# A change to a kernel

A Trainium2 kernel in raw Bass. Each change is traced through the code before it is run; then its result is given, and at the end why.

## The inputs

From the reference program:

~~~python
D_MODEL = 1024
BATCH = 1
SEQ = 4096
DEPTH = 1
N_MEM = 256
D_MIX = D_MODEL
D_GLA = D_MIX // 2
GLA_HEADS = 4
GLA_DK = (D_GLA // 2) // GLA_HEADS
GLA_DV = D_GLA // GLA_HEADS
GLA_RANK = 16
GLA_NORMALIZER = 16.0
CHUNK = 64
D_POOL = D_MIX // 4
POOL_WINDOWS = (2, 4, 8, 16)
POOL_GROUP = D_POOL // len(POOL_WINDOWS)
D_MEM = D_MIX - D_GLA - D_POOL
MEM_HEADS = 4
MEM_DH = D_MEM // MEM_HEADS
EPS = 1e-6
SPLIT_SIZES = (
    GLA_HEADS * GLA_DK,
    GLA_HEADS * GLA_DK,
    D_GLA,
    GLA_RANK,
    D_GLA,
    D_POOL,
    D_POOL,
    D_MEM,
    D_MEM,
)
D_IN = int(sum(SPLIT_SIZES))
SPLIT_IDX = [int(i) for i in np.cumsum(SPLIT_SIZES)[:-1]]
kernel_name = "hybrid_gla_pool_memxattn_block"
_drawn_inputs = setup_inputs
def setup_inputs(seed: int = 0) -> dict:
    key = jax.random.key(seed)
    ks = jax.random.split(key, 14)
    f = jnp.float32
    return {
        "x": jax.random.normal(ks[0], (BATCH, SEQ, D_MODEL), f),
        "mem": jax.random.normal(ks[1], (BATCH, N_MEM, D_MODEL), f),
        "norm_g": 1.0 + 0.02 * jax.random.normal(ks[2], (D_MODEL,), f),
        "w_in": jax.random.normal(ks[3], (D_MODEL, D_IN), f) * D_MODEL ** -0.5,
        "w_gk_up": jax.random.normal(ks[4], (GLA_RANK, GLA_HEADS * GLA_DK), f) * GLA_RANK ** -0.5,
        "b_gk": 0.01 * jax.random.normal(ks[5], (GLA_HEADS * GLA_DK,), f),
        "gla_norm_g": 1.0 + 0.02 * jax.random.normal(ks[6], (GLA_DV,), f),
        "pool_w": jax.random.normal(ks[7], (len(POOL_WINDOWS), POOL_GROUP, POOL_GROUP), f) * POOL_GROUP ** -0.5,
        "pool_scale": 1.0 + 0.02 * jax.random.normal(ks[8], (D_POOL,), f),
        "mem_norm_g": 1.0 + 0.02 * jax.random.normal(ks[9], (D_MODEL,), f),
        "w_mem_kv": jax.random.normal(ks[10], (D_MODEL, 2 * D_MEM), f) * D_MODEL ** -0.5,
        "w_out": jax.random.normal(ks[11], (D_MIX, D_MODEL), f) * D_MIX ** -0.5,
        "final_g": 1.0 + 0.02 * jax.random.normal(ks[12], (D_MODEL,), f),
    }
def setup_inputs(seed=0):
    import zlib
    import numpy as np
    out = dict(_drawn_inputs(seed))
    spreads = {}
    factors = {'norm_g': 3.26,
     'b_gk': 52.401,
     'gla_norm_g': 194.51,
     'pool_scale': 110.64,
     'mem_norm_g': 63.144,
     'final_g': 24.219}
    for name, (base, spread) in spreads.items():
        noise = np.random.default_rng([zlib.crc32(name.encode()), seed]).standard_normal(out[name].shape)
        drawn = base * np.exp(spread * noise) if base else spread * noise
        out[name] = __import__('jax').numpy.asarray(drawn.astype(out[name].dtype))
    for name, factor in factors.items():
        out[name] = (out[name] * factor).astype(out[name].dtype)
    return out
~~~

## The kernel

This version passes the check below. Parts that the changes do not touch are left out, as marked.

~~~python
from contextlib import ExitStack
import numpy as np
import concourse.bass as bass
from concourse import mybir
ALU = mybir.AluOpType
ACT = mybir.ActivationFunctionType
AX = mybir.AxisListType
F32 = mybir.dt.float32
F16 = mybir.dt.float16
I32 = mybir.dt.int32
BF16 = mybir.dt.bfloat16
P = 128
D = 1024
KT = D // P
TB = 256
NT = TB // P
CHUNK = 64
# ... lines 18 to 20 left out
DV = 128
RANK = 16
NPAIR = HEADS // 2
NMEM = 256
MT = NMEM // P
HALO = 16
EPS = 1e-6
# ... lines 28 to 41 left out
O_X, O_XS, O_MIX, O_T, O_U, O_QB = 0, 8192, 24576, 32768, 41216, 43392
O_KD, O_KE, O_V, O_GATE, O_MHL = 47488, 49536, 51584, 55680, 63872
O_KAB, O_ST, O_S, O_Y, O_QM, O_SG, O_TP, O_END = 72064, 76160, 80256, 85376, 89472, 91520, 95616, 103808
QK, GV, UM, GG, PM = range(5)
# ... lines 46 to 49 left out
WO_SLOT = ((7, 0, 1, 2), (6, 3, 4, 5))
# ... lines 51 to 76 left out
def x_base(n):
    if isinstance(n, int) and n <= WHOLE:
        return 2 * n
    return XPARTS * n - 4 * WHOLE
# ... lines 81 to 86 left out
def hybrid_block(nc, xt, x, memt, w_qk, w_v, w_qm, w_g, w_p, w_ut, w_gk_up, vecs, pool_w, counts, w_mem, w_out,
                 final_g, out):
    NB = xt.shape[0]
    ctx = ExitStack()
    with ctx:
        def sb(name, shape, dt):
            return ctx.enter_context(nc.sbuf_tensor(name, shape, dt))
        def sem(name):
            return ctx.enter_context(nc.semaphore(name))
        wres = sb("wres", [P, 2 * NPROD, 2 * 4 * 256], F16)
        wv = sb("wv", [P, 2, KT, 512], F16)
        ring = sb("ring", [P, SLOTS, 2 * 4 * 256], F16)
        wlr = sb("wlr", [P, KT, 2 * RANK], F16)
# ... lines 100 to 105 left out
        fg = sb("fg", [P, D], F32)
# ... lines 107 to 111 left out
        eps = sb("eps", [P, 2], F32)
        sca = sb("sca", [P, 88], F32)
# ... lines 114 to 116 left out
        psum_p = sb("psum_p", [P, 8], F32)
        rsum = sb("rsum", [P, 8], F32)
        wmx = sb("wmx", [P, KT], F32)
        small = sb("small", [P, 16], F32)
# ... lines 121 to 126 stand in the diff
            ap = arena[:, off // 4:(off + size) // 4]
            if dt != F32:
                ap = ap.bitcast(dt)
            if len(shape) == 2:
                ap = ap.rearrange("p (a b) -> p a b", b=shape[1])
            if len(shape) == 3:
                ap = ap.rearrange("p (a b c) -> p a b c", b=shape[1], c=shape[2])
            if len(shape) == 4:
                ap = ap.rearrange("p (a b c d) -> p a b c d", b=shape[1], c=shape[2], d=shape[3])
            return ap
        gg_d = nc.dram_tensor("gate_parts", (P, NPROD + 1, 2048), F16).ap()
        pm_d = nc.dram_tensor("side_parts", (P, NPROD + 1, 2048), F16).ap()
        fold_d = nc.dram_tensor("fold_parts", (P, KT, 256), F32).ap()
        wo_d = nc.dram_tensor("out_parts", (P, 2, 4, 2, 2, 512), F16).ap()
        xb = view(O_X, [KT, TB], F32)
        xs = view(O_XS, [2, 2, 4, 512], F16)
        mixed = view(O_MIX, [KT, TB], F32)
        sq = view(O_MIX, [KT, TB], F32)
        ta = view(O_T, [2, TB], F32)
        tm = view(O_T + 2048, [2, TB], F32)
        tb = view(O_T + 4096, [2, TB], F32)
        te = view(O_T + 6144, [2, TB], F32)
        lrs = view(O_KE, [TB], F32)
# ... lines 150 to 155 stand in the diff
        qb = view(O_QB, [NPAIR, 2, TB], F32)
        kd = view(O_KD, [NPAIR, TB], F32)
        ke = view(O_KE, [NPAIR, TB], F32)
        osq = [view(o, [2, TB], F32) for o in (O_KD, O_KE)]
        v = view(O_V, [NT, 512], F32)
        gate = view(O_GATE, [KT, TB], F32)
        mhl = view(O_MHL, [2, KT, TB], F16)
        pt = view(O_XS + 8192, [NPAIR, 8, TB], F16)
        ket = view(O_KAB, [NT, HEADS, DK], F32)
        sT = view(O_ST, [NT, 2 * NPAIR, P], F32)
        S = view(O_S, [NC + 1, NPAIR, P], F32)
        yb = view(O_Y, [D], F32)
# ... lines 168 to 172 left out
        shadow = view(O_SG, [D], BF16)
        rqk = view(O_KAB, [KT, 512 + RANK], F32)
        rv = view(O_GATE, [KT, 512], F32)
        free16 = wres[:, 4:8, :].rearrange("p s c -> p (s c)")
        rum = free16.bitcast(F32).rearrange("p (k c) -> p k c", k=KT)
# ... lines 178 to 181 left out
        memb = rf[:, 0:2048].rearrange("p (k m) -> p k m", k=KT)
        wmraw = rf[:, 2048:6144].rearrange("p (k m) -> p k m", k=KT)
        wut = rf[:, 6144:8192].rearrange("p (k m) -> p k m", k=KT)
# ... lines 185 to 208 left out
        wo = [[ring[:, s, :].rearrange("p (r k c) -> p r k c", r=2, k=2) for s in half] for half in WO_SLOT]
# ... lines 210 to 240 left out
        bank = [ctx.enter_context(nc.psum_tensor(f"bank{i}", [P, 512], F32)) for i in range(8)]
# ... lines 242 to 249 left out
        def col(n):
            return sca[:, n:n + 1]
        sw, iw, sc_in = sca[:, 0:5], sca[:, 8:13], sca[:, 16:21]
        s_o, i_o, s_m, i_m, sc_q, sc_out, e_tmp, m_tmp = (col(n) for n in range(24, 32))
        s_vk, i_vk, e_vk, m_vk = (sca[:, n:n + 2] for n in (32, 34, 36, 38))
# ... lines 255 to 261 stand in the diff
                 GG: (sc_in[:, GG:GG + 1], sc_in[:, GG:GG + 1]), PM: (sc_in[:, PM:PM + 1], sc_in[:, PM:PM + 1])}
        c_out = {QK: (qtmp, kd), UM: (ub[:, :, HALO:], qtmp), GG: (gate[:, 0:2, :], gate[:, 2:4, :]),
                 PM: (gate[:, 4:6, :], gate[:, 6:8, :])}
        d_vec, d_late, d_up, d_mem, d_wut, d_x, d_res, d_store = (
            sem(n) for n in ("d_vec", "d_late", "d_up", "d_mem", "d_wut", "d_x", "d_res", "d_store"))
        d_slot = [sem(f"d_slot{s}") for s in range(SLOTS)]
        d_kept, d_fold, d_fg, d_new, d_new0, d_raw = (
            sem(n) for n in ("d_kept", "d_fold", "d_fg", "d_new", "d_new0", "d_raw"))
        d_tile = [sem(f"d_tile{n}") for n in range(STAGES + 1)]
        d_wot = [sem(f"d_wot{n}") for n in range(4)]
        d_wqk, d_wv, d_wqm, d_wg, d_wp = (sem(n) for n in ("d_wqk", "d_wv", "d_wqm", "d_wg", "d_wp"))
        built, ident_ok, zeroed, kept, mem_sq, mem_sum, mem_ms, mem_rs, mem_n = (
            sem(n) for n in ("built", "ident_ok", "zeroed", "kept", "mem_sq", "mem_sum", "mem_ms", "mem_rs",
                             "mem_n"))
        mem_kv, fold_done, fold_out = (sem(n) for n in ("mem_kv", "fold_done", "fold_out"))
        max_in, w_sq, w_tot, tops, o_sq2 = (sem(n) for n in ("max_in", "w_sq", "w_tot", "tops", "o_sq2"))
        g_ready, w_scaled, kv_scaled, o_scaled = (sem(n) for n in ("g_ready", "w_scaled", "kv_scaled", "o_scaled"))
        hi_vk, lo_vk, hi_o, lo_o, hi_wv, lo_wv, hi_lr, lo_lr = (
            sem(n) for n in ("hi_vk", "lo_vk", "hi_o", "lo_o", "hi_wv", "lo_wv", "hi_lr", "lo_lr"))
        hi_c, lo_c, cb_ok = (sem(n) for n in ("hi_c", "lo_c", "cb_ok"))
        pe_f = {QK: sem("pe_qk"), UM: sem("pe_um"), GG: sem("pe_gg"), PM: sem("pe_pm")}
        cp = {QK: sem("cp_qk"), UM: sem("cp_um"), GG: sem("cp_gg"), PM: sem("cp_pm")}
        ad = {QK: sem("ad_qk"), UM: sem("ad_um"), GG: sem("ad_gg"), PM: sem("ad_pm")}
        qm_hi, qm_lo = (sem(n) for n in ("qm_hi", "qm_lo"))
        pe_lr, pe_logit, pe_v, pe_out, pe_ket, pe_sc, pe_ms, pe_st, pe_rb = (
            sem(n) for n in ("pe_lr", "pe_logit", "pe_v", "pe_out", "pe_ket", "pe_sc", "pe_ms", "pe_st", "pe_rb"))
        pe_pt, pe_o, pe_msq, pe_pv = (sem(n) for n in ("pe_pt", "pe_o", "pe_msq", "pe_pv"))
        lr_out, sp_ok, ex_ok, v_out, gate_out, y_nm, x_sq = (
            sem(n) for n in ("lr_out", "sp_ok", "ex_ok", "v_out", "gate_out", "y_nm", "x_sq"))
        ket_out, p_exp, p_hi, rb_st, x_hi, o_sq, o_st, m_hi = (
            sem(n) for n in ("ket_out", "p_exp", "p_hi", "rb_st", "x_hi", "o_sq", "o_st", "m_hi"))
        z_ok, gk_ok, b_ok, bl_ok, q_ok, dec_ok, kd_ok, ke_ok, pooled, y_add, y_ok = (
            sem(n) for n in ("z_ok", "gk_ok", "b_ok", "bl_ok", "q_ok", "dec_ok", "kd_ok", "ke_ok", "pooled",
                             "y_add", "y_ok"))
        sT_ok, max_ok, nmax_ok, rs_ok, s_ok, pt_out, xn_ok, og_ok, mix_g, mix_m, mix_p, mmax_ok, m_lo = (
            sem(n) for n in ("sT_ok", "max_ok", "nmax_ok", "rs_ok", "s_ok", "pt_out", "xn_ok", "og_ok",
                             "mix_g", "mix_m", "mix_p", "mmax_ok", "m_lo"))
# ... lines 299 to 304 stand in the diff
            step(1, False, True, False)
            step(2, False, False, False)
            step(3, False, False, False)
            with eng.Fori(WHOLE, NB - 1) as i:
                step(i, False, False, False)
            step(NB - 1, False, False, True)
            tail(NB)
        def is_whole(i):
            return isinstance(i, int) and i < WHOLE
        def makes_gates(i):
            return isinstance(i, int) and i == WHOLE - 2
        def makes_queries(i):
            return isinstance(i, int) and i == WHOLE - 1
# ... lines 318 to 326 left out
        def _(sp):
# ... lines 328 to 384 left out
            def residual(j, t):
                if isinstance(j, int) and j == 0 and t == 0:
                    sp.wait_ge(lo_o, KT)
                else:
                    sp.wait_ge(d_store, (j * NT + t) * 16)
                sp.dma_start(yb, x[bass.ds(j * TB + t * P, P), :]).then_inc(d_res, 16)
            def store(j, t):
                sp.wait_ge(y_ok, j * NT + t + 1)
                sp.dma_start(out[bass.ds(j * TB + t * P, P), :], yb).then_inc(d_store, 16)
            def step(i, first, second, last):
                if not last:
                    sp.wait_ge(x_hi, x_base(i + 1))
# ... lines 397 to 402 stand in the diff
                    sp.wait_ge(lo_wv, 2)
                    sp.wait_ge(lo_c, LATER[QK] + 4)
                    sp.wait_ge(lo_lr, 1)
                    for n in range(STAGES):
# ... lines 407 to 414 left out
                    for n in range(2 * STAGES, KT):
# ... lines 416 to 419 left out
                if is_whole(i):
                    if second:
                        for k in range(KT):
# ... lines 423 to 443 left out
                else:
# ... lines 445 to 448 left out
                    residual(i - 1, 0)
# ... lines 450 to 457 left out
                store(i - 1, 0)
                residual(i - 1, 1)
                if second or makes_gates(i):
                    sp.wait_ge(pe_out, 4 * i - 1)
                    whole_in(GG, gg_d, (0, 1, 2))
                    whole_in(PM, pm_d, (3,))
                    sp.wait_ge(pe_out, 4 * i)
                    whole_in(GG, gg_d, (3,))
                    whole_in(PM, pm_d, (0, 1, 2))
                elif not last:
                    sp.wait_ge(pe_out, 4 * i - 1)
                    gates_in((0, 1, 2))
                    sides_in((0,))
                    sp.wait_ge(pe_out, 4 * i)
# ... lines 472 to 481 stand in the diff
            def rms_sum(n):
                pe.wait_ge(sq_add, 3 * (n + 1))
                nc.tensor.matmul(bank[3][:, 0:TB], ones[:, :], sq[:, 0, :], start=True, stop=True).then_inc(pe_rb, 1)
            def total(g):
                pe.wait_ge(w_sq, 2 * (g + 1))
                nc.tensor.matmul(all_w[g], ones[:, :], w_top[:, 2 * g:2 * g + 1], start=True, stop=False)
                nc.tensor.matmul(all_w[g], ones[:, :], w_top[:, 2 * g + 1:2 * g + 2], start=False,
# ... lines 489 to 492 left out
            def memory_kv():
                pe.wait_ge(d_mem, 32)
                pe.wait_ge(mem_n, KT)
                for j in range(2):
                    for k in range(KT):
                        mm = nc.tensor.matmul(bank[6][:, j * NMEM:(j + 1) * NMEM], wmraw[:, k, j * P:(j + 1) * P],
                                              memb[:, k, :], start=k == 0, stop=k == KT - 1)
                mm.then_inc(mem_kv, 1)
                pe.wait_ge(lr_out, 1)
                rms_sum(1)
                for j in range(MT):
                    for k in range(KT):
                        mm = nc.tensor.matmul(bank[7][:, j * 256:(j + 1) * 256], memb[:, k, j * P:(j + 1) * P],
                                              wmraw[:, k, 256:512], start=k == 0, stop=k == KT - 1)
                mm.then_inc(mem_kv, 1)
            def fold_pool():
                pe.wait_ge(d_wut, 16)
                pe.wait_ge(d_up, 32)
                for n in range(KT // 2):
                    if n >= 2:
                        pe.wait_ge(fold_out, n - 1)
                    for k in (2 * n, 2 * n + 1):
                        for g in range(2):
                            mm = nc.tensor.matmul(bank[4 + 2 * (n % 2)][:, (k % 2) * 256 + g * P:(k % 2) * 256 + g * P + P],
# ... lines 517 to 523 left out
            def split(ap, tiles, parts):
                last = (tiles - 1, 2)
                for k in range(tiles):
                    for n, (a, b) in enumerate(((0, 0), (0, 1), (1, 0))):
                        lhs, rhs = parts(k, a, b)
                        mm = nc.tensor.matmul(ap, lhs, rhs, start=k == 0 and n == 0, stop=(k, n) == last)
                return mm
            def whole(i, g, row, b):
                for j in range(2):
                    ap = bank[b][:, j * TB:(j + 1) * TB]
                    for k in range(KT):
# ... lines 535 to 540 left out
                        for n, (p, r) in enumerate(((0, 0), (0, 1), (1, 0))):
                            mm = nc.tensor.matmul(ap, whole_parts[g][c][:, p, k % 4, j * P:(j + 1) * P],
# ... lines 543 to 545 left out
            def product(i, g, c, b, name):
# ... lines 547 to 556 left out
                for j in range(2):
                    ap = region(g, name)[:, j * P:(j + 1) * P]
                    for k in range(4):
                        for n, (p, r) in enumerate(((0, 0), (0, 1), (1, 0))):
                            mm = nc.tensor.matmul(ap, w[:, p, k, j * P:(j + 1) * P], x_part(r, b)[:, k, :],
# ... lines 562 to 564 left out
            def phase(i, g, n):
# ... lines 566 to 570 left out
                for c, b, name in PHASES[n]:
                    mm = product(i, g, c, b, name)
# ... lines 573 to 576 left out
            def out_proj(j, n, arrived=None):
                t, h = n // 2, n % 2
                if n == 0:
                    pe.wait_ge(m_hi, j + 1)
                    pe.wait_ge(m_lo, j + 1)
                if n >= 2:
                    pe.wait_ge(y_add, 4 * j + n + 3)
                if arrived is not None and t == 0:
                    for s in WO_SLOT[h]:
                        pe.wait_ge(d_slot[s], 16 * loads("out", arrived, s))
                split(bank[h][:, :], KT, lambda k, p, r: (mhl[:, p, k, t * P:(t + 1) * P],
                                                          wo[h][k // 2][:, r, k % 2, :])).then_inc(pe_out, 1)
# ... lines 589 to 591 left out
            def bank_free(i, first, b):
                if first:
                    return
                pe.wait_ge(y_add, 4 * i - 1 + b)
            def step(i, first, second, last):
# ... lines 597 to 717 left out
                for t in range(NT):
                    for p in range(NPAIR):
                        n = t * NPAIR + p
                        for odd in range(2):
                            for h in range(2):
                                r = slice(64 * h, 64 * h + 64)
                                c = slice((2 * t + odd) * CHUNK, (2 * t + odd + 1) * CHUNK)
                                mm = nc.tensor.matmul(bank[6 + h][64 * odd:64 * odd + 64, n * CHUNK:(n + 1) * CHUNK],
# ... lines 726 to 728 left out
                def mem_scores(n):
# ... lines 730 to 736 left out
                    for h in range(2):
                        for r in range(2):
                            mm = nc.tensor.matmul(bank[b][:, h * NMEM:(h + 1) * NMEM], qst[:, p, h, t * P:(t + 1) * P],
                                                  kst[:, p, h, r, :], start=r == 0, stop=r == 1)
                    mm.then_inc(pe_ms, 1)
                def states(t):
                    for p in range(NPAIR):
                        for odd in range(2):
                            for e in range(2):
                                rows, h = slice(64 * odd, 64 * odd + 64), 2 * p + e
                                n = t * NPAIR + p
                                mm = nc.tensor.matmul(bank[5 - odd][64 * e:64 * e + 64, n * DV:(n + 1) * DV],
# ... lines 749 to 751 left out
                def turn_p(n, b):
                    pe.wait_ge(p_hi, 4 * i + n + 1)
                    pe.wait_ge(p_lo, 4 * i + n + 1)
                    for h in range(2):
                        for m in range(MT):
                            for r in range(2):
                                j = (h * MT + m) * 2 + r
                                mm = nc.tensor.transpose(b16[b][:, j * P:(j + 1) * P],
                                                         phl[n % 2][:, r, h, m * P:(m + 1) * P], ident16[:, :])
                    mm.then_inc(pe_pt, 1)
                def head_out(p, b):
# ... lines 763 to 769 left out
                    for c in range(NC):
                        mm = nc.tensor.matmul(o3[:, :, c * CHUNK:(c + 1) * CHUNK], S[:, c, p, :],
# ... lines 772 to 818 left out
                for p in range(NPAIR):
                    for m in range(MT):
                        for n, (a, b) in enumerate(((0, 0), (0, 1), (1, 0))):
                            for h in range(2):
                                c = (2 * p + h) * 64
                                mm = nc.tensor.matmul(bank[2][64 * h:64 * h + 64, p * TB:(p + 1) * TB],
                                                      vm[:, a, m, c:c + 64], pt[:, p, (h * MT + m) * 2 + b, :],
                                                      start=m == 0 and n == 0, stop=m == MT - 1 and n == 2)
                mm.then_inc(pe_pv, 1)
                if last:
                    head_ms(0)
                    head_ms(1)
                    quarter(3)
                else:
                    quarter(3)
                    head_ms(0)
# ... lines 835 to 844 stand in the diff
        @block.scalar
        def _(act):
            act.dma_start(vec[:, 0:26], vecs).then_inc(d_vec, 16)
            act.dma_start(pwb, pool_w).then_inc(d_up, 16)
# ... lines 849 to 851 left out
            def mem_squares():
                act.wait_ge(d_mem, 32)
                act.wait_ge(xn_ok, 2)
                nc.scalar.activation(msq, memb, ACT.Square).then_inc(mem_sq, 1)
            def mem_rstd():
                act.wait_ge(mem_ms, 1)
                nc.scalar.activation(rmem, bank[2][:, 0:NMEM], ACT.Ln, bias=eps[:, 0:1],
                                     scale=1.0 / D).then_inc(mem_rs, 1)
                act.wait_ge(mem_rs, 1)
                nc.scalar.activation(rmem, rmem, ACT.Exp, scale=-0.5).then_inc(mem_rs, 1)
            def sum_squares(g, count):
# ... lines 863 to 866 left out
                for h in range(2):
                    if h:
                        act.wait_ge(w_sq, 2 * g + 1)
                    nc.scalar.activation(shade[g], ap[h], ACT.Square,
                                         accum_out=w_top[:, 2 * g + h:2 * g + h + 1]).then_inc(w_sq, 1)
            def squares(n):
                act.wait_ge(d_x, 16 * (n + 1))
                nc.scalar.activation(sq, xb, ACT.Square).then_inc(x_sq, 1)
# ... lines 875 to 895 left out
            def weights_hi(g, chunks):
                act.wait_ge(w_scaled, g + 1)
                for c in chunks:
                    nc.scalar.activation(whole_parts[g][c][:, 0, :, :], block_of(g, c // 2, c % 2), ACT.Copy,
                                         scale=sw[:, g:g + 1]).then_inc(hi_c, 1)
# ... lines 901 to 918 left out
            def values_hi():
                act.wait_ge(kv_scaled, 1)
                nc.scalar.activation(vm[:, 0, :, :], vraw, ACT.Copy, scale=s_v).then_inc(hi_vk, 1)
                for h in range(2):
                    r = slice(64 * h, 64 * h + 64)
                    for half in range(2):
                        nc.scalar.activation(kst[64 * half:64 * half + 64, :, h, 0, :], kraw[r, :, :], ACT.Copy,
                                             scale=s_k[r, :]).then_inc(hi_vk, 1)
# ... lines 927 to 932 left out
            def tile_square(k):
# ... lines 934 to 936 left out
                nc.scalar.activation(shadow, stage[k % STAGES], ACT.Square, scale=o_gain[:, k:k + 1],
                                     accum_out=wmx[:, k:k + 1]).then_inc(o_sq2, 1)
            def out_hi(k):
# ... lines 940 to 945 left out
                nc.scalar.activation(wot[k % 4][:, :, 0, :], stage[n].rearrange("p (h c) -> p h c", h=2),
                                     ACT.Copy, scale=o_gain[:, k:k + 1]).then_inc(hi_o, 1)
            def early_copies(i, g):
                act.wait_ge(pe_f[g], 3 * i + 1)
                nc.scalar.activation(tp[LANE[g]][0], region3(g, "a"), ACT.Copy, scale=scale[g][0]).then_inc(cp[g], 1)
                nc.scalar.activation(tp[LANE[g]][1], region3(g, "b"), ACT.Copy, scale=scale[g][1]).then_inc(cp[g], 1)
            def second_copy(i, g):
                act.wait_ge(pe_f[g], 3 * i + 2)
                nc.scalar.activation(tp[LANE[g]][2], region3(g, "a"), ACT.Copy, scale=scale[g][0]).then_inc(cp[g], 1)
            def third_copy(i, g):
                act.wait_ge(pe_f[g], 3 * i + 3)
                nc.scalar.activation(tp[LANE[g]][0], region3(g, "a"), ACT.Copy, scale=scale[g][1]).then_inc(cp[g], 1)
# ... lines 958 to 960 left out
            x_plain(0)
            act.wait_ge(w_scaled, QK + 1)
            nc.scalar.activation(wlr[:, :, 0:RANK], rqk[:, :, 512:], ACT.Copy, scale=sw[:, QK:QK + 1]).then_inc(hi_lr, 1)
            weights_hi(QK, range(4))
# ... lines 965 to 972 stand in the diff
            def norm_y(j, t):
                act.wait_ge(y_add, 4 * (j + 1) + 2 * t + 2)
                act.wait_ge(pe_ms, 4 * (j + 1))
                nc.scalar.activation(junk, yb, ACT.Square, accum_out=ysum[:, 0:1]).then_inc(y_nm, 1)
                act.wait_ge(y_nm, 6 * j + 3 * t + 1)
                nc.scalar.activation(yr[:, 1:2], ysum[:, 0:1], ACT.Ln, bias=eps[:, 0:1],
                                     scale=1.0 / D).then_inc(y_nm, 1)
                act.wait_ge(y_nm, 6 * j + 3 * t + 2)
                nc.scalar.activation(yr[:, 0:1], yr[:, 1:2], ACT.Exp, scale=-0.5).then_inc(y_nm, 1)
            def step(i, first, second, last):
# ... lines 983 to 985 left out
                nc.scalar.activation(lrs[:, :], bank[3][:, 0:TB], ACT.Copy,
                                     scale=sc_in[:, QK:QK + 1]).then_inc(lr_out, 1)
                if not first and not second:
                    norm_y(i - 2, 1)
# ... lines 990 to 993 left out
                elif is_whole(i):
# ... lines 995 to 1040 left out
                def v_copy(t):
# ... lines 1042 to 1046 left out
                    nc.scalar.activation(v[:, t, :], bank[t][:, :], ACT.Copy,
                                         scale=sc_in[:, GV:GV + 1]).then_inc(v_out, 1)
# ... lines 1049 to 1151 left out
                def p_exp_of(n):
                    act.wait_ge(max_ok, 4 * i + n + 1)
                    nc.scalar.activation(nm[:, 2 * n:2 * n + 2], mx[:, 2 * n:2 * n + 2], ACT.Copy,
                                         scale=sc_neg).then_inc(nmax_ok, 1)
# ... lines 1156 to 1162 left out
                    for h in range(2):
                        a = nc.scalar.activation(pr[n % 2][:, h, :], bank[2 + n % 2][:, h * 256:(h + 1) * 256], ACT.Exp,
                                                 bias=nm[:, 2 * n + h:2 * n + h + 1], scale=sc_ms,
                                                 accum_out=psum_p[:, 2 * n + h:2 * n + h + 1])
                    a.then_inc(p_exp, 1)
                def p_hi_of(n):
# ... lines 1169 to 1171 left out
                    for h in range(2):
                        a = nc.scalar.activation(phl[n % 2][:, 0, h, :], pr[n % 2][:, h, :], ACT.Copy,
                                                 scale=rsum[:, 2 * n + h:2 * n + h + 1])
                    a.then_inc(p_hi, 1)
                def raw_gate(n):
                    if first:
# ... lines 1178 to 1181 left out
                        nc.scalar.activation(whole_out[g][n % 2], row_of(0, g, n % 2), ACT.Copy,
                                             scale=scale[g][n % 2]).then_inc(cp[g] if n % 2 == 0 else ad[g], 4)
# ... lines 1184 to 1203 left out
                if not first:
                    norm_y(i - 1, 0)
# ... lines 1206 to 1211 left out
                for p, b in ((0, 5), (1, 4)):
                    act.wait_ge(pe_o, 2 * i + p + 1)
                    nc.scalar.activation(osq[p], bank[b][:, :].rearrange("p (a t) -> p a t", a=2),
                                         ACT.Square).then_inc(o_sq, 1)
                if first:
                    tile_square(5)
                if not last and not is_whole(i + 1):
                    x_mixed(i + 1, SG3)
                    x_mixed(i + 1, SG1)
                for p in range(NPAIR):
                    act.wait_ge(pe_msq, 2 * i + p + 1)
                    nc.scalar.activation(osq[p], bank[6 + p][:, :].rearrange("p (a t) -> p a t", a=2), ACT.Ln,
                                         bias=eps[:, 0:1], scale=1.0 / DV).then_inc(o_st, 1)
                    act.wait_ge(o_st, 4 * i + 2 * p + 1)
                    nc.scalar.activation(osq[p], osq[p], ACT.Exp, scale=-0.5).then_inc(o_st, 1)
                if first:
                    act.wait_ge(cp[PM], 4)
                    silu(1, PM)
                    nc.scalar.preload_act_table_set(EXP_LN)
# ... lines 1231 to 1242 stand in the diff
            nc.vector.memset(keep[:, :], 1.0).then_inc(kept, 1)
            dve.wait_ge(kept, 1)
            nc.vector.memset(keep[:, 0:TB:CHUNK], 0.0).then_inc(kept, 1)
            steps = [0]
# ... lines 1247 to 1250 left out
            def exponents(src, s, inv, m_tmp=m_tmp, e_tmp=e_tmp):
                after(nc.vector.tensor_scalar(m_tmp, src, TINY, None, ALU.max))
                after(nc.vector.tensor_scalar(e_tmp.bitcast(I32), m_tmp.bitcast(I32), EXP_MASK, None, ALU.bitwise_and))
                nc.vector.tensor_scalar(s.bitcast(I32), e_tmp.bitcast(I32), -1.0, SCALE_FIELD, ALU.mult, ALU.add)
                after(nc.vector.tensor_scalar(inv.bitcast(I32), e_tmp.bitcast(I32), INV_FIELD, None, ALU.add))
            def root_exponents(src, s, inv, m_tmp=m_tmp, e_tmp=e_tmp):
# ... lines 1257 to 1259 left out
                nc.vector.tensor_scalar(s.bitcast(I32), e_tmp.bitcast(I32), -1.0, ROOT_SCALE, ALU.mult, ALU.add)
                after(nc.vector.tensor_scalar(inv.bitcast(I32), e_tmp.bitcast(I32), ROOT_INV, None, ALU.add))
            def weights_scale(g):
                c = slice(g, g + 1)
                dve.wait_ge(w_tot, TOTAL[g])
                root_exponents(all_w[g], sw[:, c], iw[:, c], m_w[:, c], e_w[:, c])
                nc.vector.tensor_scalar(sc_in[:, c], iw[:, c], sc_x, None, ALU.mult).then_inc(w_scaled, 1)
            def weights_lo(g, chunks):
                for c in chunks:
                    dve.wait_ge(hi_c, LATER[g] + c + 1)
                    w = whole_parts[g][c]
                    nc.vector.scalar_tensor_tensor(w[:, 1, :, :], block_of(g, c // 2, c % 2), sw[:, g:g + 1],
                                                   w[:, 0, :, :], ALU.mult, ALU.subtract).then_inc(lo_c, 1)
# ... lines 1273 to 1302 left out
            def add_2(i, g):
# ... lines 1304 to 1306 left out
                nc.vector.scalar_tensor_tensor(cut(c_out[g][1], 0), region3(g, "d"), scale[g][1], tp[LANE[g]][0],
                                               ALU.mult, ALU.add).then_inc(ad[g], 1)
            def fold_rows(n0, signal):
                for n, half in enumerate((4, 2, 1)):
                    if n:
                        dve.wait_ge(signal, n0 + n)
                    nc.vector.tensor_tensor(sq[:, 0:half, :], sq[:, 0:half, :], sq[:, half:2 * half, :],
                                            ALU.add).then_inc(signal, 1)
            def normalise(n):
                dve.wait_ge(rb_st, 2 * n + 2)
                for k in range(KT):
                    a = nc.vector.scalar_tensor_tensor(xb[:, k, :], xb[:, k, :], gx[:, k:k + 1], sq[:, 1, :],
                                                       ALU.mult, ALU.mult)
                    if k % (KT // 2) == KT // 2 - 1:
                        a.then_inc(xn_ok, 1)
            dve.wait_ge(d_vec, 16)
            nc.vector.tensor_reduce(g_top, g_in, AX.X, ALU.max, apply_absolute_value=True).then_inc(tops, 1)
# ... lines 1324 to 1331 left out
            weights_scale(QK)
            dve.wait_ge(hi_lr, 1)
            nc.vector.scalar_tensor_tensor(wlr[:, :, RANK:], rqk[:, :, 512:], sw[:, QK:QK + 1], wlr[:, :, 0:RANK],
                                           ALU.mult, ALU.subtract).then_inc(lo_lr, 1)
# ... lines 1336 to 1342 stand in the diff
                nc.vector.tensor_scalar(e_tmp.bitcast(I32), m_tmp.bitcast(I32), EXP_MASK, None,
                                        ALU.bitwise_and).then_inc(m_st, 1)
                dve.wait_ge(m_st, 4 * n + 2)
                nc.vector.tensor_scalar(i_m.bitcast(I32), e_tmp.bitcast(I32), INV_FIELD, None,
                                        ALU.add).then_inc(m_st, 1)
# ... lines 1348 to 1357 stand in the diff
            def add_rows(j, n):
                t, h = n // 2, n % 2
                if h == 0:
                    dve.wait_ge(d_res, 16 * (NT * j + t + 1))
                dve.wait_ge(sc_ok, j + 1)
                dve.wait_ge(pe_out, 4 * j + n + 1)
                c = slice(h * 512, (h + 1) * 512)
                nc.vector.scalar_tensor_tensor(yb[:, c], bank[h][:, :], sc_out, yb[:, c], ALU.mult,
                                               ALU.add).then_inc(y_add, 1)
            def norm_rows(j, t):
                if isinstance(j, int) and j == 0 and t == 0:
                    dve.wait_ge(d_fg, 16)
                dve.wait_ge(y_add, 4 * (j + 1) + 2 * t + 2)
                dve.wait_ge(y_nm, 6 * j + 3 * t + 3)
                nc.vector.scalar_tensor_tensor(yb, yb, yr[:, 0:1], fg[:, :], ALU.mult, ALU.mult).then_inc(y_ok, 1)
            for n in range(4):
                nc.vector.memset(nm[:, n:n + 1], 0.0).then_inc(y_add, 1)
            def step(i, first, second, last):
# ... lines 1376 to 1379 left out
                for j in range(2):
                    nc.vector.tensor_scalar(tm[:, j, :], bank[5][:, j * TB:(j + 1) * TB], b_gk[:, j:j + 1], None,
                                            ALU.add).then_inc(z_ok, 1)
# ... lines 1383 to 1607 left out
                def rows(n):
                    if not first:
                        add_rows(i - 1, n)
# ... lines 1611 to 1624 left out
                rows(0)
# ... lines 1626 to 1636 left out
                rows(1)
                state(2)
                pt_copy(1, 7)
                state(3)
                pt_copy(2, 6)
                if not first:
                    norm_rows(i - 1, 0)
# ... lines 1644 to 1650 stand in the diff
                dve.wait_ge(gate_out, 2 * (i + 1))
                dve.wait_ge(pooled, 4 * (i + 1))
                nc.vector.tensor_tensor(mixed[:, 4:6, :], ub[:, :, HALO:], gate[:, 4:6, :], ALU.mult).then_inc(mix_p, 1)
# ... lines 1654 to 1660 stand in the diff
                    head(1, 4)
# ... lines 1662 to 1680 stand in the diff
            nc.gpsimd.memset(ones[:, :], 1.0).then_inc(built, 1)
            nc.gpsimd.memset(eps[:, 0:1], EPS)
            nc.gpsimd.memset(eps[:, 1:2], 0.0)
            nc.gpsimd.memset(ident[:, :], 0.0).then_inc(ident_ok, 1)
            nc.gpsimd.memset(causal[:, :], 1.0).then_inc(ident_ok, 1)
# ... lines 1686 to 1693 left out
            def fold_rows(n0):
                for n, half in enumerate((4, 2, 1)):
                    if n:
                        pool.wait_ge(sq_add, n0 + n)
                    nc.gpsimd.tensor_tensor(sq[:, 0:half, :], sq[:, 0:half, :], sq[:, half:2 * half, :],
                                            ALU.add).then_inc(sq_add, 1)
            def x_plain(n):
                for k in range(2):
                    pool.wait_ge(x_hi, x_base(n) + k + 1)
                    ap = [xs[:, 0, r, 2 * k:2 * k + 2, :].rearrange("p b (k t) -> p k b t", k=4) for r in range(2)]
                    nc.gpsimd.tensor_tensor(ap[1], xb[:, 4 * k:4 * k + 4, :].rearrange("p k (b t) -> p k b t", b=2),
                                            ap[0], ALU.subtract).then_inc(x_lo, 1)
            def x_mixed(n, b):
                m = X_READY[b]
                pool.wait_ge(x_hi, x_base(n) + m)
                nc.gpsimd.tensor_tensor(x_part(1, b), sg[(m - 3) % 2], x_part(0, b), ALU.subtract).then_inc(x_lo, 1)
# ... lines 1710 to 1843 left out
~~~

## The check

Each version is built for the chip and then run in the instruction-level simulator with its race detector on. The run must end, and the outputs must be finite and agree with the reference within bounds. A version can fail by a data race, a semaphore race, a deadlock, NaN or inf, wrong values, a read of memory that it has not written, or a refusal by the build. The simulator fills memory that was never written with NaN and refuses most reads of bytes that still belong to an earlier tile.

## Change 1, to the kernel above

~~~diff
--- before.py
+++ after.py
@@ -121,6 +121,7 @@
         ysum, yr, mmax = small[:, 0:2], small[:, 2:4], small[:, 4:8]
         kvmax = small[:, 8:12]
         idle = small[:, 12:15]
+        last_sum, last_bias, last_root = small[:, 8:10], small[:, 10:11], small[:, 11:12]
         g_in, g_mem, b_gk, o_gain = vec[:, 0:8], vec[:, 8:16], vec[:, 16:18], vec[:, 18:26]
         def view(off, shape, dt):
             size = int(np.prod(shape)) * (2 if dt in (F16, BF16) else 4)
@@ -150,6 +151,7 @@
         s2 = view(O_T, [2, HALO + TB], F32)
         s4 = view(O_T + 2176, [2, HALO + TB], F32)
         junk = view(O_QM, [D], BF16)
+        yt = [view(O_X + 4096 * t, [D], F32) for t in range(NT)]
         pr = [view(O_T + 2048 * b, [2, NMEM], F32) for b in range(2)]
         phl = [view(O_T + 4096 + 2048 * b, [2, 2, NMEM], F16) for b in range(2)]
         ub = view(O_U, [2, HALO + TB], F32)
@@ -255,7 +257,8 @@
         s_v, s_k, i_v, i_k = (col(n) for n in (32, 33, 34, 35))
         sc_ms, sc_neg, s_g, i_g, e_g, m_g, sc_x, g_top = (col(n) for n in range(40, 48))
         gx = sca[:, 48:56]
-        e_w, m_w, w_top, qm_s = sca[:, 56:61], sca[:, 64:69], sca[:, 72:82], sca[:, 82:83]
+        e_w, m_w, w_top, qm_s, sc_last = (
+            sca[:, n:m] for n, m in ((56, 61), (64, 69), (72, 82), (82, 83), (83, 84)))
         all_w = [bank[b][:, g:g + 1] for g, b in ((QK, 7), (GV, 7), (UM, 5), (GG, 2), (PM, 5))]
         all_g, all_vk, all_o = bank[5][:, 7:8], bank[2][:, 8:10], bank[7][:, 16:24]
         scale = {QK: (sc_q, sc_in[:, QK:QK + 1]), UM: (sc_in[:, UM:UM + 1], qm_s),
@@ -299,6 +302,8 @@
         w_sum, halo_ok, sq_add, p_lo, x_lo, m_all, s_carry, sg_ok = (
             sem(n) for n in ("w_sum", "halo_ok", "sq_add", "p_lo", "x_lo", "m_all", "s_carry", "sg_ok"))
         m_st, sc_ok, cut_ok = (sem(n) for n in ("m_st", "sc_ok", "cut_ok"))
+        d_tail = [sem(f"d_tail{t}") for t in range(NT)]
+        half_max, y_gain, y_end = (sem(n) for n in ("half_max", "y_gain", "y_end"))
         block = ctx.enter_context(nc.Block())
         def run_blocks(eng, step, tail):
             step(0, True, False, False)
@@ -397,6 +402,10 @@
                     sp.wait_ge(x_lo, x_base(i + 1))
                     sp.dma_start(xb, xt[i + 1] if isinstance(i, int) else xt[bass.ds(i + 1, 1)].rearrange(
                         "a p k t -> (a p) k t")).then_inc(d_x, 16)
+                else:
+                    sp.wait_ge(x_lo, x_base(NB))
+                    for t in range(NT):
+                        sp.dma_start(yt[t], x[(NB - 1) * TB + t * P:(NB - 1) * TB + (t + 1) * P, :]).then_inc(d_tail[t], 16)
                 if first:
                     sp.wait_ge(fold_out, 4)
                     sp.dma_start(fold_d, rum[:, :, 0:256]).then_inc(d_fold, 16)
@@ -472,10 +481,12 @@
                     gates_in((3, 4, 5, 6))
                 store(i - 1, 1)
             def tail(n):
-                for t in range(NT):
-                    residual(n - 1, t)
-                    store(n - 1, t)
-                sp.wait_ge(d_store, 16 * NT * n)
+                r = (n - 1) * TB
+                sp.wait_ge(y_end, 1)
+                sp.dma_start(out[r:r + P, :], yt[0]).then_inc(d_store, 16)
+                sp.wait_ge(y_end, 2)
+                sp.dma_start(out[r + P:r + TB, 512:], yt[1][:, 512:]).then_inc(d_store, 16)
+                sp.wait_ge(d_store, 16 * (NT * n + 1))
             run_blocks(sp, step, tail)
         @block.tensor
         def _(pe):
@@ -835,10 +846,17 @@
                     head_ms(1)
             def tail(n):
                 mix_sum(n - 1)
-                for b in range(4):
-                    if b < 2:
-                        bank_free(n, False, b)
-                    out_proj(n - 1, b)
+                for q, b in enumerate((4, 5, 2, 3)):
+                    t, h = q // 2, q % 2
+                    for k in range(KT):
+                        if q == 0 and k % 2 == 0:
+                            pe.wait_ge(m_hi, n + k // 2)
+                            pe.wait_ge(m_lo, n + k // 2)
+                        for j, (p, r) in enumerate(((0, 0), (0, 1), (1, 0))):
+                            mm = nc.tensor.matmul(bank[b][:, :], mhl[:, p, k, t * P:(t + 1) * P],
+                                                  wo[h][k // 2][:, r, k % 2, :], start=k == 0 and j == 0,
+                                                  stop=k == KT - 1 and j == 2)
+                    mm.then_inc(pe_out, 1)
             for i in range(NB):
                 step(i, i == 0, i == 1, i == NB - 1)
             tail(NB)
@@ -965,8 +983,6 @@
             sum_squares(GV, 16)
             def mixed_hi(n):
                 act.wait_ge(m_st, 4 * n + 4)
-                if isinstance(n, int) and n == NB - 1:
-                    act.wait_ge(pe_out, 4 * n)
                 if isinstance(n, int) and n == 0:
                     act.wait_ge(lo_o, KT)
                 nc.scalar.activation(mhl[:, 0, :, :], mixed, ACT.Copy, scale=s_m).then_inc(m_hi, 1)
@@ -1231,12 +1247,37 @@
                 if not last and not is_whole(i + 1):
                     x_mixed(i + 1, SG2)
                     x_mixed(i + 1, SG4)
-                if last:
-                    norm_y(i - 1, 1)
             def tail(n):
-                mixed_hi(n - 1)
-                norm_y(n - 1, 0)
-                norm_y(n - 1, 1)
+                act.wait_ge(m_st, 4 * n)
+                act.wait_ge(pe_out, 4 * (n - 1))
+                for k in range(0, KT, 2):
+                    nc.scalar.activation(mhl[:, 0, k:k + 2, :], mixed[:, k:k + 2, :], ACT.Copy, scale=s_m).then_inc(m_hi, 1)
+                norm_y(n - 2, 1)
+                added, norms = 4 * n, 6 * (n - 1)
+                act.wait_ge(y_add, added + 2)
+                nc.scalar.activation(junk, yt[0], ACT.Square, accum_out=ysum[:, 0:1]).then_inc(y_nm, 1)
+                act.wait_ge(y_nm, norms + 1)
+                nc.scalar.activation(yr[:, 1:2], ysum[:, 0:1], ACT.Ln, bias=eps[:, 0:1], scale=1.0 / D).then_inc(y_nm, 1)
+                act.wait_ge(y_nm, norms + 2)
+                nc.scalar.activation(yr[:, 0:1], yr[:, 1:2], ACT.Exp, scale=-0.5).then_inc(y_nm, 1)
+                act.wait_ge(y_add, added + 3)
+                act.wait_ge(y_nm, norms + 3)
+                nc.scalar.activation(junk[:, 0:512], yt[1][:, 0:512], ACT.Square,
+                                     accum_out=last_sum[:, 0:1]).then_inc(y_nm, 1)
+                act.wait_ge(y_add, added + 4)
+                nc.scalar.activation(junk[:, 512:], yt[1][:, 512:], ACT.Square,
+                                     accum_out=last_sum[:, 1:2]).then_inc(y_nm, 1)
+                act.wait_ge(y_nm, norms + 5)
+                act.wait_ge(y_gain, 1)
+                nc.scalar.activation(last_root, last_sum[:, 1:2], ACT.Ln, bias=last_bias, scale=1.0 / D).then_inc(y_nm, 1)
+                act.wait_ge(y_nm, norms + 6)
+                nc.scalar.activation(last_root, last_root, ACT.Exp, scale=-0.5).then_inc(y_nm, 1)
+                act.wait_ge(y_nm, norms + 7)
+                act.wait_ge(y_gain, 2)
+                nc.scalar.activation(yt[1][:, 0:512], yt[1][:, 0:512], ACT.Copy, scale=last_root).then_inc(y_nm, 1)
+                act.wait_ge(y_nm, norms + 8)
+                r = (n - 1) * TB + P
+                act.dma_start(out[r:r + P, 0:512], yt[1][:, 0:512]).then_inc(d_store, 16)
             run_blocks(act, step, tail)
         @block.vector
         def _(dve):
@@ -1336,7 +1377,7 @@
             nc.vector.tensor_scalar(sc_q, sc_in[:, QK:QK + 1], QSCALE, None, ALU.mult).then_inc(g_ready, 1)
             nc.vector.memset(qm_s, 2.0 ** -QBITS).then_inc(g_ready, 1)
             weights_lo(QK, range(4))
-            def mixed_scale(n):
+            def mixed_scale(n, scale_out=sc_out):
                 dve.wait_ge(m_all, n + 1)
                 nc.vector.tensor_scalar(m_tmp, bank[6][:, 0:1], TINY, None, ALU.max).then_inc(m_st, 1)
                 dve.wait_ge(m_st, 4 * n + 1)
@@ -1348,10 +1389,8 @@
                 nc.vector.tensor_scalar(s_m.bitcast(I32), e_tmp.bitcast(I32), -1.0, SCALE_FIELD, ALU.mult,
                                         ALU.add).then_inc(m_st, 1)
                 dve.wait_ge(m_st, 4 * n + 3)
-                nc.vector.tensor_scalar(sc_out, i_m, i_o, None, ALU.mult).then_inc(sc_ok, 1)
+                nc.vector.tensor_scalar(scale_out, i_m, i_o, None, ALU.mult).then_inc(sc_ok, 1)
             def mixed_lo(n):
-                if isinstance(n, int) and n == NB - 1:
-                    norm_rows(n - 1, 1)
                 dve.wait_ge(m_hi, n + 1)
                 nc.vector.scalar_tensor_tensor(mhl[:, 1, :, :], mixed, s_m, mhl[:, 0, :, :], ALU.mult,
                                                ALU.subtract).then_inc(m_lo, 1)
@@ -1644,7 +1683,8 @@
                 pt_copy(3, 7)
                 if not last:
                     dve.wait_ge(xn_ok, 2 * (i + 2))
-                rows(2)
+                if not last:
+                    rows(2)
                 if first:
                     head(0, 5)
                     head(1, 4)
@@ -1654,7 +1694,12 @@
                 dve.wait_ge(pe_pv, i + 1)
                 nc.vector.scalar_tensor_tensor(mixed[:, 6:8, :], bank[2][:, :].rearrange("p (a t) -> p a t", a=2), i_v,
                                                gate[:, 6:8, :], ALU.mult, ALU.mult).then_inc(mix_m, 1)
-                if not last:
+                if last:
+                    dve.wait_ge(mix_p, i + 1)
+                    dve.wait_ge(mix_m, i + 1)
+                    nc.vector.tensor_reduce(mmax[:, 2:3], mixed[:, 4:8, :], AX.XY, ALU.max,
+                                            apply_absolute_value=True).then_inc(half_max, 1)
+                else:
                     rows(3)
                 if not first:
                     head(0, 5)
@@ -1662,19 +1707,47 @@
                 dve.wait_ge(mix_p, i + 1)
                 dve.wait_ge(mix_m, i + 1)
                 dve.wait_ge(mix_g, 2 * (i + 1))
-                nc.vector.tensor_reduce(mmax[:, 1:2], mixed, AX.XY, ALU.max,
-                                        apply_absolute_value=True).then_inc(mmax_ok, 1)
                 if last:
-                    rows(3)
-                elif not first:
-                    norm_rows(i - 1, 1)
+                    nc.vector.tensor_reduce(mmax[:, 3:4], mixed[:, 0:4, :], AX.XY, ALU.max,
+                                            apply_absolute_value=True).then_inc(half_max, 1)
+                    dve.wait_ge(half_max, 2)
+                    nc.vector.tensor_tensor(mmax[:, 1:2], mmax[:, 2:3], mmax[:, 3:4], ALU.max).then_inc(mmax_ok, 1)
+                    rows(2)
+                else:
+                    nc.vector.tensor_reduce(mmax[:, 1:2], mixed, AX.XY, ALU.max,
+                                            apply_absolute_value=True).then_inc(mmax_ok, 1)
+                    if not first:
+                        norm_rows(i - 1, 1)
             def tail(n):
-                mixed_scale(n - 1)
-                mixed_lo(n - 1)
-                for t in range(NT):
-                    add_rows(n - 1, 2 * t)
-                    add_rows(n - 1, 2 * t + 1)
-                    norm_rows(n - 1, t)
+                mixed_scale(n - 1, sc_last)
+                for k in range(0, KT, 2):
+                    dve.wait_ge(m_hi, n + k // 2)
+                    nc.vector.scalar_tensor_tensor(mhl[:, 1, k:k + 2, :], mixed[:, k:k + 2, :], s_m, mhl[:, 0, k:k + 2, :],
+                                                   ALU.mult, ALU.subtract).then_inc(m_lo, 1)
+                add_rows(n - 2, 3)
+                norm_rows(n - 2, 1)
+                dve.wait_ge(sc_ok, n)
+                added, norms = 4 * n, 6 * (n - 1)
+                for q, b in enumerate((4, 5, 2, 3)):
+                    t, c = q // 2, slice(512 * (q % 2), 512 * (q % 2) + 512)
+                    if q % 2 == 0:
+                        dve.wait_ge(d_tail[t], 16)
+                    dve.wait_ge(pe_out, 4 * (n - 1) + q + 1)
+                    nc.vector.scalar_tensor_tensor(yt[t][:, c], bank[b][:, :], sc_last, yt[t][:, c], ALU.mult,
+                                                   ALU.add).then_inc(y_add, 1)
+                    if q == 1:
+                        dve.wait_ge(y_add, added + 2)
+                        dve.wait_ge(y_nm, norms + 3)
+                        nc.vector.scalar_tensor_tensor(yt[0], yt[0], yr[:, 0:1], fg[:, :], ALU.mult,
+                                                       ALU.mult).then_inc(y_end, 1)
+                    if q == 2:
+                        dve.wait_ge(y_nm, norms + 4)
+                        nc.vector.tensor_scalar(last_bias, last_sum[:, 0:1], 1.0 / D, EPS, ALU.mult, ALU.add).then_inc(y_gain, 1)
+                        nc.vector.tensor_tensor(yt[1][:, 0:512], yt[1][:, 0:512], fg[:, 0:512], ALU.mult).then_inc(y_gain, 1)
+                dve.wait_ge(y_add, added + 4)
+                dve.wait_ge(y_nm, norms + 7)
+                nc.vector.scalar_tensor_tensor(yt[1][:, 512:], yt[1][:, 512:], last_root, fg[:, 512:], ALU.mult,
+                                               ALU.mult).then_inc(y_end, 1)
             run_blocks(dve, step, tail)
         @block.gpsimd
         def _(pool):
~~~

### Trace

1. Inventory, in diff order.
   - `last_sum`, `last_bias`, `last_root`: `small` columns 8 to 11, over `kvmax`.
   - `yt[0]`, `yt[1]`: bytes 0 to 4095 and 4096 to 8191, over `xb`.
   - `sc_last`: `sca` column 83.
   - New semaphores: `d_tail[0..1]`, `half_max`, `y_gain`, `y_end`.
   - SP: loads `yt` in the last step; its tail has two stores and a final wait.
   - PE tail: banks 4, 5, 2, 3, with split waits on `m_hi` and `m_lo`.
   - ACT: a wait leaves `mixed_hi`; `norm_y(i - 1, 1)` leaves the last step; the tail is new and includes a DMA.
   - DVE: `mixed_scale` takes a target; `mixed_lo` loses `norm_rows`; `rows(2)` and `rows(3)` move in the last step; the maximum is cut in two; the tail is new.

2. Sizes. `xb` is 8*256*4 = 8192 bytes, and two [1024] F32 tiles fill exactly that. `xs` begins at 8192. `w_top` ends at 82 and `qm_s` is 82, so column 83 of 88 is free among the printed names. About 150 semaphores can be counted from the printed names, against the 256 on the core, of which some are reserved.

3. Can the `yt` DMA overwrite `xb` while it is needed? SP waits `x_lo >= x_base(NB)`, with NB = 16. Printed pool code gives 2 increments per plain tile, and continuity of `x_base` at `WHOLE` gives XPARTS = 6. Thus x_base(16) counts every part of tiles 0 to 15. Tile 15 is converted in step 14, so the count is reached. Each low part waits `x_hi` at its own `m`, so the last `x_lo` implies the last `x_hi`, although the `x_hi` wait is absent from the else branch. Squares and normalisation precede conversion. The next tile's work on `xb` stands under `not last` wherever it is printed. The region is free; some readers are left out and are not guessed at.

4. `y_add` counts. Four memsets start it, and `add_rows(j, n)` takes it to 4(j+1)+n+1. For j = 14: rows(0) gives 61, rows(1) 62, rows(2) 63, and the tail's `add_rows(n - 2, 3)` gives 64. `added` = 64, and the four tail additions give 65 to 68. PE's quarter(3) waits 4*14+3+3 = 62, supplied by rows(1), which did not move. Does anything printed in the last step need 63 or 64? Only `norm_y(i - 1, 1)` did, and it moved to the tail.

5. `y_nm` counts. `norm_y(14, 1)` ends at 6*14+6 = 90, and `norms` = 6*15 = 90. Then ACT gives 91, 92, 93 for row tile 0; 94 and 95 for the two squares; 96 Ln, 97 Exp, 98 Copy. DVE waits 93, 94 and 97, each the intended producer.

6. Mixed halves. Before the tail `m_hi` and `m_lo` stand at 15. ACT's four copies take `m_hi` to 16, 17, 18, 19. DVE waits n + k//2 = 16..19, and PE waits the same for k = 0, 2, 4, 6. `act.wait_ge(m_st, 4 * n)` is 64 = 4*15+4, so `s_m` is ready. `act.wait_ge(pe_out, 4 * (n - 1))` = 60 covers all `out_proj(14, ...)` reads of `mhl`, replacing the wait dropped from `mixed_hi`.

7. PE banks. Old readers of bank 5 and bank 4 are ACT's squares and DVE's `head`; both precede `mix_g`. Bank 2 is read by the `mix_m` instruction. Bank 3 holds memory scores, read by `p_exp` and the maxima, which lead through `p_hi` and the PV product to `mix_m`. DVE waits all of these before `mmax_ok`; PE's first tail product waits `m_hi` 16, which follows `m_st`, `m_all` and the maximum. Banks 0 and 1 still hold row tile (14, 1), and the tail leaves them alone, so the dropped `bank_free` waits are not needed. Each accumulation opens with start at k = 0, j = 0 and covers one 512-column bank.

8. Would `mixed_scale` destroy the scale that pending rows need? `add_rows(14, 3)` reads `sc_out`, while the tail writes `sc_last`. The new additions read `sc_last` after `dve.wait_ge(sc_ok, n)`, which is 16. That closes the same-engine read after write.

9. Cut maximum. In the last step mixed 4:8 is reduced after `mix_p` and `mix_m`, and mixed 0:4 after `mix_g`. `half_max >= 2` precedes the combining `tensor_tensor`. Absolute values are taken in both halves, so `mmax[:, 1:2]` equals the former value. Columns 2 and 3 have no other printed user.

10. Is `yr[:, 0:1]` rewritten by ACT while `norm_rows(14, 1)` reads it? ACT's new Exp follows `y_add >= 66`. DVE issues that increment two instructions after `norm_rows`. The Trainium skill's PSUM page calls the ScalarE and VectorE queues strict FIFO and says engine-attached increments fire on completion. The in-order read therefore finishes before the later addition's increment. The kernel leans on that elsewhere: `exponents` leaves its `s` write unsignalled and signals the following instruction.

11. Row tile 0: `d_tail[0]`, additions, Square (91), Ln, Exp (93), then DVE scales in place after 66 and 93 and sets `y_end` 1. `junk` and `ysum` are free, since `norm_y` waited on its own Square and Ln. `norm_y(14, 1)` needs `y_add` 64, and DVE reaches that after its lows, whose `m_hi` values ACT issues earlier: no cycle.

12. Row tile 1: addition 67, Square to `last_sum` 0 (94). DVE then forms sum/D + EPS and multiplies the first half by `fg`; 94 proves both that the addition landed and that the Square's read ended. Addition 68, Square (95), and Ln with `bias=last_bias` gives ln(total/D + EPS), after `y_gain` 1. Exp gives the root. ACT scales the first half after `y_gain` 2; DVE multiplies the second half by root and `fg` after 68 and 97. Each column receives gain and root exactly once. The pointer operands are [P, 1] F32 in SBUF, and every name is written before its read.

13. Stores. ACT waits 98 before its DMA; SP waits `y_end` 1 and 2. The three DRAM targets are disjoint. `d_store` stands at 16*30 after `store(14, 1)`, plus 3*16 = 16*33, equal to `16 * (NT * n + 1)`. Could ACT's increment satisfy an earlier residual wait? ACT's DMA depends on rows(2) of tile 14, which waits `d_res` from the last residual, issued after SP passed its final intermediate `d_store` wait. Only the total remains, which needs every DMA.

14. SP's last step: `store(14, 0)` follows `norm_rows(14, 0)`, still in the DVE step; `residual(14, 1)` then feeds rows(2). `store(14, 1)` waits `y_ok` 30, from the DVE tail, which needs nothing further from SP: both `yt` loads were issued at the start of the step.

15. Weighing. No count, bank or operand disagrees. The riskiest new access is the DMA of `yt` over `xb`, closed by `sp.wait_ge(x_lo, x_base(NB))`; next is the reuse of `yr`, closed by in-order completion on DVE. The remaining risk lies in omitted users of the `xb` bytes, `mmax` columns 2 and 3, or `sca` column 83. The forecast is a pass.

Verdict before the run: it passes the check (chance of passing: 87 in 100).

### Result

The version passed the check. It also gave the right result on a Trainium2 chip.

## Why change 1 passed

A near version failed with a data race:

~~~text
RaceCondition: Single-core race (core 0)
READ(sca) without proper synchronization with prior op WRITE(sca) which is DVE instruction #1571, but this READ is only synchronized with DVE instructions through #1570.
Prior Instruction I-18576 : DVE TensorScalarPtr wait:S[m_st]>=63 out=[dt.float32@sca_set+29:[[88, 128], [1, 1]]] in=[dt.float32@sca_set+27:[[88, 128], [1, 1]], dt.float32@sca_set+25:[[88, 128], [1, 1]]] op0=AluOpType.mult reverse0=False op1=AluOpType.bypass reverse1=False apply_transpose=False is_tensor_scalar_addr=False is_scalar_tensor_tensor=False is_tensor_tensor_scan=False negate_second_output=False  update:S[sc_ok]++1
[cut]
~~~

From that version to this one:

~~~diff
--- before.py
+++ after.py
@@ -258,5 +258,6 @@
         sc_ms, sc_neg, s_g, i_g, e_g, m_g, sc_x, g_top = (col(n) for n in range(40, 48))
         gx = sca[:, 48:56]
-        e_w, m_w, w_top, qm_s = sca[:, 56:61], sca[:, 64:69], sca[:, 72:82], sca[:, 82:83]
+        e_w, m_w, w_top, qm_s, sc_last = (
+            sca[:, n:m] for n, m in ((56, 61), (64, 69), (72, 82), (82, 83), (83, 84)))
         all_w = [bank[b][:, g:g + 1] for g, b in ((QK, 7), (GV, 7), (UM, 5), (GG, 2), (PM, 5))]
         all_g, all_vk, all_o = bank[5][:, 7:8], bank[2][:, 8:10], bank[7][:, 16:24]
@@ -1377,5 +1378,5 @@
             nc.vector.memset(qm_s, 2.0 ** -QBITS).then_inc(g_ready, 1)
             weights_lo(QK, range(4))
-            def mixed_scale(n):
+            def mixed_scale(n, scale_out=sc_out):
                 dve.wait_ge(m_all, n + 1)
                 nc.vector.tensor_scalar(m_tmp, bank[6][:, 0:1], TINY, None, ALU.max).then_inc(m_st, 1)
@@ -1389,5 +1390,5 @@
                                         ALU.add).then_inc(m_st, 1)
                 dve.wait_ge(m_st, 4 * n + 3)
-                nc.vector.tensor_scalar(sc_out, i_m, i_o, None, ALU.mult).then_inc(sc_ok, 1)
+                nc.vector.tensor_scalar(scale_out, i_m, i_o, None, ALU.mult).then_inc(sc_ok, 1)
             def mixed_lo(n):
                 dve.wait_ge(m_hi, n + 1)
@@ -1719,5 +1720,5 @@
                         norm_rows(i - 1, 1)
             def tail(n):
-                mixed_scale(n - 1)
+                mixed_scale(n - 1, sc_last)
                 for k in range(0, KT, 2):
                     dve.wait_ge(m_hi, n + k // 2)
@@ -1733,5 +1734,5 @@
                         dve.wait_ge(d_tail[t], 16)
                     dve.wait_ge(pe_out, 4 * (n - 1) + q + 1)
-                    nc.vector.scalar_tensor_tensor(yt[t][:, c], bank[b][:, :], sc_out, yt[t][:, c], ALU.mult,
+                    nc.vector.scalar_tensor_tensor(yt[t][:, c], bank[b][:, :], sc_last, yt[t][:, c], ALU.mult,
                                                    ALU.add).then_inc(y_add, 1)
                     if q == 1:
~~~

The easiest place to break was the output scale. The tail computes tile 15's scale while one addition of tile 14, `add_rows(n - 2, 3)`, is still to come, and that addition reads `sc_out`. What keeps it right is `mixed_scale(n - 1, sc_last)`: the new scale goes to column 83 and `sc_out` keeps tile 14's value. The four tail additions read `sc_last` after `dve.wait_ge(sc_ok, n)`, 16.

In the near version the tail wrote `sc_out`. The message names that write: `sca_set+29` is `sc_out`, with `wait:S[m_st]>=63` = 4*15+3. It does not name the reader. Likely it is `add_rows(14, 3)`, whose `dve.wait_ge(sc_ok, j + 1)` asks for 15 while the write raises `sc_ok` to 16, so that wait does not cover the write; the message puts the read's cover at the instruction before, #1570. That read wanted tile 14's scale; ordering it after the write would have handed it tile 15's.

In the kernel before the change, the last step's `rows(3)` came before `mixed_scale(n - 1)`, so the old scale was read first. The deciding rule comes from the message, and the VectorE page agrees that the DRAIN after each op does not make such a read safe: in the check, a read following a write on VectorE needs a wait or an explicit drain that covers that write.

The trace in hindsight. Step 8 decided it: it asked whether `mixed_scale` would "destroy the scale that pending rows need" and closed it with `sc_last` and the wait for `sc_ok` 16. Step 15 did not rank this scale among the riskiest accesses, though the near version failed exactly there. Steps 3, 9 and 15 rested partly on left-out lines for other users of `xb`, `mmax` columns 2 and 3 and `sca` column 83; the pass settles these for the simulator, and the chip run gave the right result. The reuse of `yr` in step 10 is likewise accepted by the race detector.

To carry over. When an addition is moved behind the computation of the next tile's scale, check that the new scale has its own column and that each reader's semaphore count covers the write of the value it is meant to read.
